# A change to a kernel

A Trainium2 kernel in raw Bass. Each change is traced through the code before it is run; then its result is given, and at the end why.

## The inputs

From the reference program:

~~~python
D_MODEL = 1024
BATCH = 1
SEQ = 256
DEPTH = 1
N_META = 16
EPS = 1e-6
D_HY = 512
HY_GROUPS = 8
HY_SHORT = 3
HY_EMB = 33
HY_BANDS = (HY_EMB - 1) // 2
HY_FFN = 64
HY_TARGET = 1e-2
HY_DECAY_HI = 0.3
HY_DECAY_LO = 1.5
D_RG = 1024
RG_HEADS = 8
RG_HEAD_DIM = D_RG // RG_HEADS
RG_CONV = 4
RG_C = 8.0
PEER_HEADS = 8
N_KEYS = 128
N_EXPERTS = N_KEYS * N_KEYS
D_KEY = 256
D_HALF = D_KEY // 2
PEER_TOPK = 16
PEER_CHUNK = 16
D_IN = 3 * D_HY + 2 * D_RG + 2 * D_MODEL
DEPTH_2 = 2
N_A = DEPTH_2 // 2
N_B = DEPTH_2 - N_A
HEAD_DIM = 64
CHUNK = 128
N_SG = 12
SG_WIDTH = N_SG * HEAD_DIM
DIL_PAIRS = ((128, 1), (512, 4), (2048, 16))
HEADS_PER_DIL = 4
N_DIL_HEADS = HEADS_PER_DIL * len(DIL_PAIRS)
DIL_Q_WIDTH = N_DIL_HEADS * HEAD_DIM
DIL_OUT_WIDTH = HEADS_PER_DIL * HEAD_DIM
N_MEM = 256
MEM_HEADS = 4
MEM_WIDTH = MEM_HEADS * HEAD_DIM
N_EXPERTS_2 = 16
N_EXPERT_GROUPS = 4
EXPERTS_PER_GROUP = N_EXPERTS_2 // N_EXPERT_GROUPS
TOP_K = 2
D_EXPERT = 1024
MOE_BLOCK = 128
def setup_inputs(seed=0):
    out = dict(first_inputs(seed))
    for name, value in second_inputs(seed + 1).items():
        if name != "x":
            out[name + "_2"] = value
    return out
def setup_inputs(seed=0):
    import zlib
    import numpy as np
    out = dict(_drawn_inputs(seed))
    spreads = {}
    factors = {'rg_gate_b': 4.338, 'sg_ln_g_2': 8.0, 'sg_ln_b_2': 8.0, 'hy_freq': 2.734}
    for name, (base, spread) in spreads.items():
        noise = np.random.default_rng([zlib.crc32(name.encode()), seed]).standard_normal(out[name].shape)
        drawn = base * np.exp(spread * noise) if base else spread * noise
        out[name] = __import__('jax').numpy.asarray(drawn.astype(out[name].dtype))
    for name, factor in factors.items():
        out[name] = (out[name] * factor).astype(out[name].dtype)
    return out
~~~

## The kernel

This version passes the check below. Parts that the changes do not touch are left out, as marked.

~~~python
import math
from contextlib import ExitStack
import numpy as np
import concourse.bass as bass
from concourse import mybir
F32 = mybir.dt.float32
U32 = mybir.dt.uint32
ALU = mybir.AluOpType
ACT = mybir.ActivationFunctionType
X_AXIS = mybir.AxisListType.X
P = 128
D = 1024
DC = D // P
T = 256
TT = T // P
NM = 16
L = T + NM
EPS = 1e-6
D_HY = 512
HT = D_HY // P
# ... lines 21 to 40 left out
HD = 64
MEM_H = 4
MEM_W = MEM_H * HD
MEM_PAIRS = MEM_H // 2
DILS = ((128, 1), (512, 4), (2048, 16))
HPD = 4
N_DH = HPD * len(DILS)
NE = 16
NGRP = 4
EPG = NE // NGRP
ALPHA = 4 ** 0.25
# ... lines 52 to 65 left out
class Room:
    def __init__(self, total, at=0):
        self.total, self.at = total, at
    def take(self, n):
        o = self.at
        self.at += n
        assert self.at <= self.total, (self.at, self.total)
        return o
# ... lines 74 to 76 left out
    def by(self, ins, eng=None):
# ... lines 78 to 85 left out
def keep_busy(pe, bank, ident, n):
    for _ in range(n):
        pe.matmul(bank[:, 0:P], ident, ident, start=True, stop=True)
# ... lines 89 to 93 left out
        cut = K.cut
        self.K, self.tile, self.out = K, tile, out
        self.turn_banks, self.query_bank, self.score_banks = turn_banks, query_bank, score_banks
        self.p_banks, self.value_bank = p_banks, value_bank
        self.XT = cut(xt, P, DC, P)
# ... lines 99 to 107 left out
        K, t = self.K, self.tile
# ... lines 109 to 118 left out
        K = self.K
# ... lines 120 to 131 left out
        K = self.K
# ... lines 133 to 140 left out
        K = self.K
# ... lines 142 to 154 left out
        K = self.K
# ... lines 156 to 168 left out
        K = self.K
# ... lines 170 to 184 left out
def front_stage(K):
    nc, cut, bank, sem, d, ident, H = K.nc, K.cut, K.bank, K.sem, K.dram, K.ident, K.h_res
# ... lines 187 to 192 left out
    HALF = P // 2
    SLOTS_FIRST, SLOTS_ALL, PICKS_FIRST = 8, 12, 48
    LATE_TILES = PROJ_TILES - T_G2
    at = Room(K.cols)
# ... lines 197 to 206 left out
    SM = cut(at.take(290), P, 290)
# ... lines 208 to 235 left out
    HID = cut(hids, P, L)
# ... lines 237 to 247 left out
    SS, RSTD = SM[:, 280:283], SM[:, 284:287]
# ... lines 249 to 253 left out
    S = [cut(base, P, PH, 2, NKEYS) for base in (th, tail + DC * T)]
# ... lines 255 to 258 left out
    XT = [cut(base, P, DC, P) for base in (gatew + 2 * D, tail + 2 * DC * T)]
# ... lines 260 to 292 left out
    PSS, PMS, PROOT, NEG, FSS = few[:, 0:4], few[:, 4:6], few[:, 6:8], few[:, 8:9], few[:, 10:12]
    WARM = few[:, 12:13]
# ... lines 295 to 300 left out
    QUERIES = ((0, 0, 0, 2, 4, 5), (0, 0, 2, 4, 6, 7)) + tuple(
# ... lines 302 to 306 left out
    MEMORY = [(layer, kind, i) for layer in range(2) for kind in range(2) for i in range(2)]
# ... lines 308 to 315 left out
    uses, last = [0] * SLOTS_ALL, [None] * SLOTS_ALL
# ... lines 317 to 322 left out
        last[s] = j
    def scored(u):
        t, h = u // PH, u % PH
        for g, (qt, k, lo, hi, _, _) in enumerate(QUERIES):
# ... lines 327 to 336 left out
    s_sq, s_root, s_nT, s_turn = sem("mix_squares"), sem("mix_root"), sem("mix_nT"), sem("mix_turned")
# ... lines 338 to 346 left out
    s_sg, s_u, s_utm, s_ut = sem("mix_gelu"), sem("mix_u"), sem("mix_u_turned"), sem("mix_u_tok")
# ... lines 348 to 358 left out
    s_h, s_route, s_zero = sem("peer_h"), sem("peer_route_step"), sem("peer_sum_zero")
    s_memw = [sem(f"peer_memory_{kind}_in") for kind in ("and_key_weights", "value_weights")]
    s_kvm, s_kv = sem("peer_memory_mm"), sem("peer_memory_keys_values")
    K.s_win_q, K.s_a0 = K.lasting_sem("att0_win_q_in"), K.lasting_sem("att0_tile0_gate_mm")
    s_win_a = sem("att0_win_a_in")
    K.s_win = {n: K.lasting_sem(f"att0_win_{n}_in") for n in "bc"}
# ... lines 365 to 367 left out
    with nc.Block() as block:
# ... lines 369 to 463 left out
        def _(act):
# ... lines 465 to 479 left out
            def tile_out(n):
# ... lines 481 to 487 left out
                else:
                    t, m = divmod(n - T_G2, LATE_TILES)
                    a.activation(G2[:, m, t * P:(t + 1) * P], bank[n % 2][:, 0:P], ACT.Sigmoid,
                                 bias=col("pbias", T_G2 + m)).then_inc(s_ev, 1)
# ... lines 492 to 566 left out
            def root(t):
                for n in range(2):
                    act.wait_ge(s_res, 2 * t + n + 1)
                    a.activation(JUNK[t][:, n, :], H[:, t, n * 512:(n + 1) * 512], ACT.Square,
                                 accum_out=PSS[:, 2 * t + n:2 * t + n + 1]).then_inc(s_psq, 1)
                act.wait_ge(s_pms, t + 1)
                a.activation(PROOT[:, t:t + 1], PMS[:, t:t + 1], ACT.Sqrt).then_inc(s_proot, 1)
            def turned(t):
                for n in range(2):
                    act.wait_ge(s_tr, 2 * t + n + 1)
                    a.activation(XT[t][:, 4 * n:4 * n + 4, :], bank[TURN_BANKS[t][n]][:, :].rearrange("p (a b) -> p a b", a=4),
                                 ACT.Copy).then_inc(s_xt, 1)
            def queries_out(g):
                t, k, lo, hi, b, _ = QUERIES[g]
# ... lines 581 to 584 left out
            def scores_out(g):
                t, k, lo, hi, _, b = QUERIES[g]
                act.wait_ge(s_sm, g + 1)
                a.activation(S_FLAT[t][:, k * 512 + lo * P:k * 512 + hi * P], bank[b][:, lo * P:hi * P], ACT.Copy).then_inc(s_s, 1)
            def memory_out(j):
                layer, kind, i = MEMORY[j]
# ... lines 591 to 598 left out
            def final_squares(t):
                act.wait_ge(s_s, NQ)
                act.wait_ge(s_kvm, NM_JOBS)
                for n in range(2):
                    act.wait_ge(s_h, 2 * t + n + 1)
                    a.activation(PROD[:, n * 512:(n + 1) * 512], H[:, t, n * 512:(n + 1) * 512], ACT.Square,
                                 accum_out=PSS[:, 2 * t + n:2 * t + n + 1]).then_inc(s_psq, 1)
# ... lines 606 to 670 left out
        def _(te):
# ... lines 672 to 689 left out
            def turn_chunk(c):
                if c >= 3:
                    chunk_ready(c - 3)
                cs = slice(c * P, (c + 1) * P)
# ... lines 694 to 804 left out
            def turn(t):
                te.wait_ge(s_xf, t + 1)
                for c in range(DC):
                    m = pe.transpose(bank[TURN_BANKS[t][c // 4]][:, c % 4 * P:(c % 4 + 1) * P], XF[t][:, c * P:(c + 1) * P], ident)
                    if c % 4 == 3:
                        m.then_inc(s_tr, 1)
            def queries(g):
                t, k, lo, hi, b, _ = QUERIES[g]
# ... lines 813 to 821 left out
            def scores(g):
                t, k, lo, hi, _, b = QUERIES[g]
# ... lines 824 to 829 left out
            def memory(j):
                layer, kind, i = MEMORY[j]
# ... lines 832 to 876 left out
            for u in range(UNITS):
# ... lines 878 to 881 left out
                for k in range(0, R, 2):
# ... lines 883 to 889 left out
                    for half in range(2):
                        for j, banks in ((0, STRAIGHT), (1, CROSSED)):
                            row = SLOT[slot_of[u * R + k + j]]
                            for lo in (0, HALF):
                                to = HALF - lo if j else lo
# ... lines 895 to 928 left out
        def _(ve):
            ch = Count(K.s_dve)
            ch.n = K.dve_n
            def do(ins):
                ch.by(ins, ve)
# ... lines 934 to 1023 left out
            def rg_scan(dr):
                ve.wait_ge(s_mu, dr + 1)
                first = 0 if dr == 0 else L - 1
# ... lines 1027 to 1103 left out
            def step(ins):
                steps.by(ins, ve)
# ... lines 1106 to 1217 left out
ROUTE_COLS = 800
KV_COLS = ROUTE_COLS + 4 * 512
WIN_Q = KV_COLS
# ... lines 1221 to 1228 left out
class Router:
    def __init__(self, K, sem, at, layer, turn_banks, logit_bank, idle_bank, x_turned):
        cut = K.cut
        self.K, self.layer = K, layer
        self.turn_banks, self.logit_bank, self.idle_bank, self.XT = turn_banks, logit_bank, idle_bank, x_turned
# ... lines 1234 to 1269 left out
        K = self.K
# ... lines 1271 to 1293 left out
    def scalar_turned(self, act, a, t):
        for n in range(2):
            act.wait_ge(self.s_mm, TURNED_MM + 2 * t + n + 1)
            a.activation(self.XT[:, 4 * n:4 * n + 4, t * P:(t + 1) * P],
                         self.K.bank[self.turn_banks[2 * t + n]][:, :].rearrange("p (a b) -> p a b", a=4),
                         ACT.Copy).then_inc(self.s_xt, 1)
    def scalar_exps(self, act, a):
        K = self.K
        act.wait_ge(self.s_vec, LOGITS_READ)
        for t in range(TT):
            a.activation(K.PRB[:, t, :], self.LGT[:, t, :], ACT.Exp, bias=K.NM_[:, t:t + 1],
                         accum_out=K.SUMS[:, t:t + 1]).then_inc(self.s_xt, 1)
    def vector_logits(self, ve, do, v, mean, rstd):
        K = self.K
# ... lines 1308 to 1314 left out
        v.tensor_reduce(K.NM_, self.LGT, X_AXIS, ALU.max, negate=True).then_inc(self.s_vec, 1)
    def vector_choose(self, ve, do, v):
        K = self.K
# ... lines 1318 to 1349 left out
        K = self.K
# ... lines 1351 to 1353 left out
def gating_stage(K):
    nc, cut, bank, d, ident, H = K.nc, K.cut, K.bank, K.dram, K.ident, K.h_res
# ... lines 1356 to 1358 left out
    CW = SG_W + MEM_W
    CC = CW // P
    GC = SG_W // P
    GATED = (2, 3, 6)
    OUT = ((4, 5), (0, 1))
# ... lines 1364 to 1370 stand in the diff
    MIX = cut(low.take(TT * CW), P, TT, CW)
    SCR = cut(low.take(D), P, D)
    SGO = cut(low.take(SG_W), P, SG_W)
    stats_at = low.take(128)
    stats = cut(stats_at, P, 128)
    MEAN, SS, RSTD = (stats[:, 32 + 4 * n:34 + 4 * n] for n in range(3))
    PART = stats[:, 66:70]
    GMEAN, GSS, GRSTD = (stats[:, 48 + 4 * n:50 + 4 * n] for n in range(3))
    WARM = stats[:, 64:65]
    SGB = stats[:, 72:72 + N_SG]
    at = Room(moe_base(K, 9), moe_base(K, 10))
    pt = at.take(CC * T)
    MIXT = cut(pt, P, CC, T)
    router = Router(K, sem, low, 0, (2, 3, 6, 7), 4, 0, cut(at.take(DC * T), P, DC, T))
    assert moe_base(K, 4) <= WIN_A and XT_1 + DC * P <= K.cols
    WIN = {"a": cut(WIN_A, P, DC, 512), "b": cut(WIN_B, P, DC, 512), "c": cut(WIN_C, P, DC, 512)}
    at = Room(moe_base(K, 5), moe_base(K, 6))
    sb, qt = at.take(MEM_H * T), at.take(MEM_PAIRS * P)
    heads = MemoryHeads(K, lambda name: sem("tile1_" + name), 1, XT_1, qt, sb, pt, stats_at, cut(MIX_MEM[1], P, MEM_W),
                        (4, 5), 7, (4, 5), (6, 7), 2)
    XT = [cut(XT_0, P, DC, P), heads.XT]
    SGW = cut(at.take(N_SG * P), P, N_SG, P)
    at = Room(moe_base(K, 6), moe_base(K, 7))
    UG = cut(at.take(TT * 2 * SG_W), P, TT, 2 * SG_W)
    SGG = cut(at.take(SG_W), P, SG_W)
    at = Room(moe_base(K, 7), moe_base(K, 9))
    WO = cut(at.take(CC * D), P, CC, D)
    CENT = MIX
    GV = UG[:, :, SG_W:]
    CENTG = MIX[:, :, 0:SG_W]
    K.s_moe_w = [K.lasting_sem(f"moe0_w{i}_in") for i in range(MOE_SLOTS)]
# ... lines 1402 to 1406 left out
    s_sgw, s_sgp, s_wo, s_par = (sem(n + "_in") for n in ("gate_weights", "gate_params", "wout", "norm_params"))
# ... lines 1408 to 1411 left out
    s_res, s_mean, s_sq, s_var, s_root = (sem(n) for n in ("residual", "mean", "squares", "variance", "root"))
    s_zero = sem("zero")
    with nc.Block() as block:
        @block.sync
        def _(sp):
# ... lines 1417 to 1420 left out
            sp.dma_start(SGG, d["sg_ln_g"].partition_broadcast(P)).then_inc(s_sgp, 16)
            sp.dma_start(SGO, d["sg_ln_b"].partition_broadcast(P)).then_inc(s_sgp, 16)
            sp.dma_start(WO, rows("w_out0", CC)).then_inc(s_wo, 16)
            sp.wait_ge(heads.s_mm, HQ_MM)
            sp.dma_start(LG, d["ln1_g"][0].partition_broadcast(P)).then_inc(s_par, 16)
            sp.dma_start(LB, d["ln1_b"][0].partition_broadcast(P)).then_inc(s_par, 16)
            def experts(*slots):
                for i in slots:
                    moe_load(K, sp, 0, i, 0).then_inc(K.s_moe_w[i], 16)
# ... lines 1430 to 1441 left out
        def _(pool):
# ... lines 1443 to 1449 left out
        def _(act):
# ... lines 1451 to 1458 left out
            def gate_squares(t):
                act.wait_ge(s_gmean, t + 1)
                a.activation(SCR[:, 0:SG_W], GV[:, t, :], ACT.Square, bias=GMEAN[:, t:t + 1],
                             accum_out=GSS[:, t:t + 1]).then_inc(s_gsq, 1)
# ... lines 1463 to 1497 left out
        def _(te):
# ... lines 1499 to 1565 left out
        def _(ve):
            ch = Count(K.s_dve)
            ch.n = K.dve_n
            def do(ins):
                ch.by(ins, ve)
# ... lines 1571 to 1614 left out
            ve.wait_ge(s_par, 32)
            do(v.memset(K.GS8, -BIG))
            for t in range(TT):
                for n in range(2):
                    ve.wait_ge(s_om, 2 * t + n + 1)
                    o = H[:, t, n * 512:(n + 1) * 512]
                    v.tensor_tensor_reduce(o, o, bank[OUT[t][n]][:, :], 1.0, 0.0, ALU.add, ALU.add,
                                           PART[:, 2 * t + n:2 * t + n + 1]).then_inc(s_res, 1)
                ve.wait_ge(s_res, 2 * t + 2)
                do(v.tensor_tensor(MEAN[:, t:t + 1], PART[:, 2 * t:2 * t + 1], PART[:, 2 * t + 1:2 * t + 2], ALU.add))
                v.tensor_scalar(MEAN[:, t:t + 1], MEAN[:, t:t + 1], -1.0 / D, None, ALU.mult).then_inc(s_mean, 1)
            ve.wait_ge(s_mean, TT)
            for t in range(TT):
                do(v.scalar_tensor_tensor(CENT[:, t, :], H[:, t, :], MEAN[:, t:t + 1], LG, ALU.add, ALU.mult))
            ve.wait_ge(s_sq, TT)
            v.tensor_scalar(SS, SS, 1.0 / D, LN_EPS, ALU.mult, ALU.add).then_inc(s_var, 1)
            ve.wait_ge(s_root, 1)
            do(v.reciprocal(RSTD, RSTD))
            router.vector_logits(ve, do, v, MEAN, RSTD)
            do(v.scalar_tensor_tensor(H[:, 0, :], CENT[:, 0, :], RSTD[:, 0:1], LB, ALU.mult, ALU.add))
            router.vector_choose(ve, do, v)
            do(v.scalar_tensor_tensor(H[:, 1, :], CENT[:, 1, :], RSTD[:, 1:2], LB, ALU.mult, ALU.add))
# ... lines 1637 to 1645 stand in the diff
    def sem(name):
        return K.sem(f"att1_{name}")
    HEADS = N_DH + MEM_H
    PAIRS = HEADS // 2
    DPAIRS = N_DH // 2
    CW = HPD * HD + MEM_W
    CC = CW // P
    VW = N_DH * HD // 2
    SCORES, TURNED, VALUES = (2, 3), (4, 5), (6, 7)
    MEM_COLS = HPD * HD
    OUT = ((2, 3), (0, 1))
    MIX_CHUNKS, MIX_BANKS = ((2, 3), (0, 1)), (0, 4)
    MKT, MV = K.MKT[1], K.MV[1]
    at = Room(moe_base(K, 4), moe_base(K, 6))
# ... lines 1660 to 1676 stand in the diff
    PB, CENT = cut(pb, P, 2, TT * T), cut(pb, P, TT, D)
    PT = cut(at.take(2 * 4 * P), P, 2, 4, P)
    MIX = cut(at.take(TT * CW), P, TT, CW)
    LG = cut(at.take(D), P, D)
    LB = cut(at.take(D), P, D)
    stats = cut(at.take(400), P, 400)
    NEGM, LSUM, RL = (stats[:, 64 * n:64 * n + TT * HEADS].rearrange("p (t h) -> p t h", t=TT) for n in range(3))
    MEAN, SS, RSTD, WARM = stats[:, 200:202], stats[:, 202:204], stats[:, 204:206], stats[:, 206:207]
    PART = stats[:, 208:212]
    router = Router(K, sem, at, 1, (4, 5, 6, 7), 0, 2, cut(oall, P, DC, T))
    low, lex, lsm = (stats[:, 224 + 24 * n:248 + 24 * n] for n in range(3))
    K.s_moe_w = [K.lasting_sem(f"moe1_w{i}_in") for i in range(MOE_SLOTS)]
# ... lines 1689 to 1700 left out
    s_wo, s_par = sem("wout_in"), sem("norm_params_in")
    s_pm, s_pj = sem("proj_mm"), sem("proj")
    s_sm, s_sc, s_sb, s_ex, s_tm, s_pt, s_vm = (sem(n) for n in (
# ... lines 1704 to 1706 left out
    s_res, s_mean, s_sq, s_var, s_root = (sem(n) for n in ("residual", "mean", "squares", "variance", "root"))
# ... lines 1708 to 1710 left out
    def keys_of(h, t):
        here = [n for n, (tile, k) in enumerate(blocks(h)) if tile == t]
        return slice(here[0] * P, (here[-1] + 1) * P)
    with nc.Block() as block:
        @block.sync
        def _(sp):
# ... lines 1717 to 1720 left out
            sp.dma_start(LG, d["ln1_g"][1].partition_broadcast(P)).then_inc(s_par, 16)
            sp.dma_start(LB, d["ln1_b"][1].partition_broadcast(P)).then_inc(s_par, 16)
            def experts(*slots):
# ... lines 1724 to 1741 stand in the diff
            K.clear_stale(pool)
            router.gpsimd(pool, nc.gpsimd, K.IOTA)
        @block.scalar
        def _(act):
            def leave(kind, i):
# ... lines 1747 to 1754 left out
                a.activation(dst, src, ACT.Copy).then_inc(s_pj, 1)
            def exps(p):
                for h in (2 * p, 2 * p + 1):
# ... lines 1758 to 1760 left out
                    for t in range(TT):
                        ks = keys_of(h, t)
                        act.wait_ge(s_sb, TT * n + t + 1)
                        a.activation(PB[:, h % 2, ks], SB[:, h % 2, ks], ACT.Exp, bias=NEGM[:, t, h:h + 1],
                                     accum_out=LSUM[:, t, h:h + 1]).then_inc(s_ex, 1)
            def turned(p):
                for h in (2 * p, 2 * p + 1):
                    n, there = len(blocks(h)), place(h)
                    act.wait_ge(s_tm, there + 1)
                    if there >= 2:
                        act.wait_ge(s_vm, there - 1)
                    a.activation(PT[:, h % 2, 0:n, :], bank[TURNED[h % 2]][:, 0:n * P].rearrange("p (a b) -> p a b", a=n),
                                 ACT.Copy).then_inc(s_pt, 1)
            def mix_turned(n):
                act.wait_ge(s_mt, n + 1)
                a.activation(MIXT[n], bank[MIX_BANKS[n]][:, :].rearrange("p (a b) -> p a b", a=2),
                             ACT.Copy).then_inc(s_mixt, 1)
# ... lines 1778 to 1793 left out
            for t in range(TT):
                router.scalar_turned(act, a, t)
                act.wait_ge(s_mean, t + 1)
                if t:
                    act.wait_ge(s_sq, t)
                a.activation(SCR, H[:, t, :], ACT.Square, bias=MEAN[:, t:t + 1], accum_out=SS[:, t:t + 1]).then_inc(s_sq, 1)
            act.wait_ge(s_var, 1)
            a.activation(RSTD, SS, ACT.Sqrt).then_inc(s_root, 1)
# ... lines 1802 to 1804 left out
        def _(te):
            def project(kind, i):
# ... lines 1807 to 1817 left out
                for c in range(DC):
                    if kind == "v":
                        to, left, right = b[:, 0:VW], XT[:, c, i // 2 * P:(i // 2 + 1) * P], WV[:, c, i % 2 * VW:(i % 2 + 1) * VW]
                    else:
                        to, left, right = b[:, 0:T], (WK if kind == "k" else WIN)[:, c, cols], XT[:, c, :]
# ... lines 1823 to 1836 left out
            def turn(p):
                for h in (2 * p, 2 * p + 1):
                    te.wait_ge(s_ex, TT * place(h) + TT)
                    if place(h) >= 2:
                        te.wait_ge(s_pt, place(h) - 1)
                    for n in range(len(blocks(h))):
                        m = pe.transpose(bank[TURNED[h % 2]][:, n * P:(n + 1) * P], PB[:, h % 2, n * P:(n + 1) * P], ident)
                    m.then_inc(s_tm, 1)
# ... lines 1845 to 1907 left out
        def _(ve):
            ch = Count(K.s_dve)
            ch.n = K.dve_n
            def do(ins):
                ch.by(ins, ve)
            def highest(p):
                for h in (2 * p, 2 * p + 1):
# ... lines 1915 to 1919 left out
                    if h < N_DH:
                        v.scalar_tensor_tensor(SB[:, h % 2, 0:n], bank[SCORES[h % 2]][:, 0:n], ATT_SCALE, BIAS[:, h, :],
                                               ALU.mult, ALU.add).then_inc(s_sc, 1)
                    else:
                        v.tensor_scalar(SB[:, h % 2, 0:n], bank[SCORES[h % 2]][:, 0:n], ATT_SCALE, None, ALU.mult).then_inc(s_sc, 1)
                    ve.wait_ge(s_sc, there + 1)
# ... lines 1926 to 1931 left out
            v.memset(SS, 0.0).then_inc(s_zero, 1)
# ... lines 1933 to 1989 left out
            ve.wait_ge(s_par, 32)
            do(v.memset(K.GS8, -BIG))
            for t in range(TT):
                for n in range(2):
                    ve.wait_ge(s_om, 2 * t + n + 1)
                    o = H[:, t, n * 512:(n + 1) * 512]
                    v.tensor_tensor_reduce(o, o, bank[OUT[t][n]][:, :], 1.0, 0.0, ALU.add, ALU.add,
                                           PART[:, 2 * t + n:2 * t + n + 1]).then_inc(s_res, 1)
                ve.wait_ge(s_res, 2 * t + 2)
                do(v.tensor_tensor(MEAN[:, t:t + 1], PART[:, 2 * t:2 * t + 1], PART[:, 2 * t + 1:2 * t + 2], ALU.add))
                v.tensor_scalar(MEAN[:, t:t + 1], MEAN[:, t:t + 1], -1.0 / D, None, ALU.mult).then_inc(s_mean, 1)
            ve.wait_ge(s_mean, TT)
            for t in range(TT):
                do(v.scalar_tensor_tensor(CENT[:, t, :], H[:, t, :], MEAN[:, t:t + 1], LG, ALU.add, ALU.mult))
            ve.wait_ge(s_sq, TT)
            v.tensor_scalar(SS, SS, 1.0 / D, LN_EPS, ALU.mult, ALU.add).then_inc(s_var, 1)
            ve.wait_ge(s_root, 1)
            do(v.reciprocal(RSTD, RSTD))
            router.vector_logits(ve, do, v, MEAN, RSTD)
            do(v.scalar_tensor_tensor(H[:, 0, :], CENT[:, 0, :], RSTD[:, 0:1], LB, ALU.mult, ALU.add))
            router.vector_choose(ve, do, v)
            do(v.scalar_tensor_tensor(H[:, 1, :], CENT[:, 1, :], RSTD[:, 1:2], LB, ALU.mult, ALU.add))
# ... lines 2012 to 2018 stand in the diff
    return K.cols - slots * DC * 512
def moe_slot(K, i):
    return K.cut(moe_base(K, i + 1), P, DC // 2, 2, 512)
def moe_load(K, sp, layer, i, pair):
    name, h = MOE_STEPS[i // 2]
    src = K.dram[name][layer * NE + pair * 2 + h:layer * NE + pair * 2 + h + 1, :, i % 2, :]
    return sp.dma_start(moe_slot(K, (pair * HALVES + i) % MOE_SLOTS), src.rearrange("o p (c j n) -> p (o c) j n", j=2, n=512))
def moe_stage(K, layer):
    nc, cut, bank, d, ident, H = K.nc, K.cut, K.bank, K.dram, K.ident, K.h_res
    v, a, pe = nc.vector, nc.scalar, nc.tensor
    last_layer = layer == 1
    def sem(name):
        return K.sem(f"moe{layer}_{name}")
    C = P // 2
    PAIRS = NE // 2
    STEPS = MOE_STEPS
    NS = len(STEPS)
    AHEAD = MOE_SLOTS
    LAPS = [len(range(k, PAIRS * HALVES, AHEAD)) for k in range(AHEAD)]
# ... lines 2038 to 2053 stand in the diff
    XT = next_turned(K)
    IOTA, RK, GT, TMPA, TMPB, RS = K.IOTA, K.RK, K.GT, K.TMPA, K.TMPB, K.RS
    CNT, NPF, NPASS, NSTEPS = K.CNT, K.NPF, K.NPASS, K.NSTEPS
    FIRST_FREE = PAIRS * HALVES - (AHEAD - 2)
    s_w = K.s_moe_w
    s_par, s_np = sem("params_in"), sem("passes")
# ... lines 2060 to 2066 stand in the diff
    if not last_layer:
        K.s_att_w = [K.lasting_sem(f"att1_{n}_weights_in") for n in ("value", "key", "query")]
# ... lines 2069 to 2075 stand in the diff
            for e in range(PAIRS):
                if before_last and e == PAIRS - 1:
                    before_last()
                body(q, e)
            if epilogue:
                epilogue(q * PAIRS + (PAIRS - 1))
        def load():
            eng.wait_ge(s_np, 1)
            loaded.append(eng.value_load(NPASS[0:1, 0:1], min_val=1, max_val=PASSES))
        loaded = []
        one_pass(0, load)
# ... lines 2087 to 2119 stand in the diff
            if last_layer:
                for t in range(TT):
                    sp.wait_ge(s_fin, t + 1)
                    sp.dma_start(K.out[t * P:(t + 1) * P, :], H[:, t, :]).then_inc(s_out, 16)
                sp.wait_ge(s_out, 16 * TT)
        @block.gpsimd
        def _(pool):
            K.clear_stale(pool)
        @block.scalar
        def _(act):
# ... lines 2130 to 2162 stand in the diff
            if not last_layer:
                for t in range(TT):
                    for n in range(2 - t):
                        act.wait_ge(s_xt, 2 * t + n + 1)
                        a.activation(XT[:, 4 * n:4 * n + 4, t * P:(t + 1) * P],
# ... lines 2168 to 2190 stand in the diff
                                      RING[s % AHEAD][:, c % (DC // 2), j, :], start=(c == 0), stop=(c == DC - 1))
                    if c % (DC // 2) == DC // 2 - 1:
# ... lines 2193 to 2233 stand in the diff
        def _(ve):
            ch = Count(K.s_dve)
            ch.n = K.dve_n
            def do(ins):
                ch.by(ins, ve)
            full = [P, TT, NE]
            def at_col(x):
                return slice(x, x + 1) if isinstance(x, int) else bass.ds(x, 1)
# ... lines 2242 to 2245 left out
                                        None, ALU.is_equal).then_inc(s_pk, 1)
            def prologue(m):
                since(ve, s_xm, m * 2)
                build(m)
# ... lines 2250 to 2257 stand in the diff
                for q in range(PASSES):
                    do(v.tensor_tensor(GT[:, :, q * NE:(q + 1) * NE], TMPB, RS.unsqueeze(2).to_broadcast(full), ALU.mult))
                for q in range(1, PASSES):
                    do(v.tensor_scalar(RK[:, :, q * NE:(q + 1) * NE], TMPA, 1.0 + q * C, None, ALU.subtract))
                do(v.tensor_reduce(CNT, bank[7][:, 2 * NE:3 * NE], X_AXIS, ALU.max))
                do(v.tensor_scalar(NPF, CNT, C + 0.5, 1.0, ALU.is_gt, ALU.add))
                for q in range(2, PASSES):
                    do(v.scalar_tensor_tensor(NPF, CNT, q * C + 0.5, NPF, ALU.is_gt, ALU.add))
# ... lines 2266 to 2277 stand in the diff
                for t in range(TT):
                    for j in range(2):
                        v.tensor_scalar(PG[:, t, j * C:(j + 1) * C], IOTA[:, 0:C], RK[:, t, at_col(n * 2 + j)],
                                        GT[:, t, at_col(n * 2 + j)], ALU.is_equal, ALU.mult).then_inc(s_pg, 1)
                if not last:
                    ve.wait_ge(s_xm, n * 2 + 2)
                    build(n + 1)
                since(ve, s_htm, n * 2)
                for b in range(2):
# ... lines 2287 to 2313 stand in the diff
                ve.wait_ge(s_root, t + 1)
                do(v.reciprocal(RSTD[:, t:t + 1], RSTD[:, t:t + 1]))
# ... lines 2316 to 2322 stand in the diff
def moe_stage_1(K):
    moe_stage(K, 1)
STAGES = (front_stage, gating_stage, moe_stage_0, dilated_stage, moe_stage_1)
def build(nc, dram, out):
    with ExitStack() as ctx:
        K = Kit()
        K.nc, K.dram, K.out = nc, dram, out
        K.lasting_sem = lambda name: ctx.enter_context(nc.semaphore(name))
        K.bank = [ctx.enter_context(nc.psum_tensor(f"bank{i}", [P, 512], F32)) for i in range(8)]
        K.h_res = ctx.enter_context(nc.sbuf_tensor("h_res", [P, TT, D], F32))
        K.ident = ctx.enter_context(nc.sbuf_tensor("ident", [P, P], F32))[:, :]
        K.cols = 50900
        arena = ctx.enter_context(nc.sbuf_tensor("arena", [P, K.cols], F32))
        def cut(at, p, *shape):
            n = math.prod(shape)
            ap = arena[0:p, at:at + n]
            names = "abcd"[:len(shape)]
            if len(shape) == 1:
                return ap
            return ap.rearrange(f"p ({' '.join(names)}) -> p {' '.join(names)}", **dict(zip(names, shape)))
# ... lines 2343 to 2345 left out
        K.cut, K.clear_stale = cut, clear_stale
        route = Room(ROUTE_COLS)
        K.IOTA = cut(route.take(P), P, P)
        K.RK, K.GT = (cut(route.take(TT * PASSES * NE), P, TT, PASSES * NE) for _ in range(2))
        K.PRB, K.MSK, K.SEL, K.OH, K.TMPA, K.TMPB = (cut(route.take(TT * NE), P, TT, NE) for _ in range(6))
        K.PAIR = cut(route.take(8 * 6), P, 8, 6)
        K.GS8, K.M8, K.E8F, K.G8 = (cut(route.take(16), P, TT, 8) for _ in range(4))
        K.E8, K.GI8 = (cut(route.take(16), P, TT, 8).bitcast(U32) for _ in range(2))
        K.NM_, K.SUMS, K.RS, K.GRPF = (cut(route.take(2), P, 2) for _ in range(4))
        K.CNT, K.NPF = (cut(route.take(1), P, 1) for _ in range(2))
        K.NPASS, K.NSTEPS, K.NMORE = (cut(route.take(1), P, 1).bitcast(U32) for _ in range(3))
        kv = Room(KV_COLS, ROUTE_COLS)
        K.MKT, K.MV = [None] * 2, [None] * 2
        for layer in (1, 0):
            K.MKT[layer] = cut(kv.take(2 * T), P, 2, T)
            K.MV[layer] = cut(kv.take(2 * MEM_W), P, 2, MEM_W)
        K.WIN_Q = cut(WIN_Q, P, DC, MEM_W)
        K.s_ident = K.lasting_sem("identity_then_iota")
        K.s_dve = K.lasting_sem("dve_chain")
        K.dve_n = 0
        K.stale = []
# ... lines 2367 to 2400 left out
def kernel(**inputs):
# ... lines 2402 to 2456 left out
    dram = {k[3:]: nc.dram_tensor(k, x.shape, _mybir.dt.from_np(x.dtype), kind="ExternalInput").ap() for k, x in arrays.items()}
# ... lines 2458 to 2461 left out
~~~

## The check

Each version is built for the chip and then run in the instruction-level simulator with its race detector on. The run must end, and the outputs must be finite and agree with the reference within bounds. A version can fail by a data race, a semaphore race, a deadlock, NaN or inf, wrong values, a read of memory that it has not written, or a refusal by the build. The simulator fills memory that was never written with NaN and refuses most reads of bytes that still belong to an earlier tile. The race detector takes semaphore waits and drains, with what follows from them, as order. Queue order serves between TensorE's matmuls and transposes, except in the row-tile case below; on another engine it does not order a compute instruction's write after an earlier compute instruction's read, whatever the distance. It also counts as data races, when nothing orders them, two engines on one PSUM bank and 32-partition quadrant, reads included; two matmuls from different row tiles of one tiling mode into one bank and quadrant; and two Pool instructions in which different Q7 cores both read or both write the same 16 partitions, the cores being counted from each operand's start partition. A wait on an engine's compute instruction covers its earlier compute instructions. Most reads of SBUF or PSUM bytes last written under another tensor's name are refused, padding included.

## Change 1, to the kernel above

~~~diff
--- before.py
+++ after.py
@@ -1364,7 +1364,7 @@
     CHUNKS = {"a": (512, 1024), "b": (1024, 1536), "c": (0, 512)}
     MIX_ORDER = ((6, 7), (4, 5), (0, 1), (2, 3))
     MIX_BANKS = (7, 2, 7, 2)
-    low = Room(moe_base(K, MOE_SLOTS), WIN_Q)
+    low = Room(moe_base(K, EARLY_SLOTS), WIN_Q)
     LG = cut(low.take(D), P, D)
     LB = cut(low.take(D), P, D)
     assert low.at == MIX_AT
@@ -1637,9 +1637,9 @@
             router.vector_ranks(ve, do, v)
             K.dve_n = ch.n
 def dilated_weights(K):
-    return [K.cut(moe_base(K, slots), P, DC, w) for slots, w in ((8, N_DH * HD), (2, N_DH * HD), (4, N_DH * HD + MEM_W))]
+    return [K.cut(moe_base(K, slots), P, DC, w) for slots, w in ((10, N_DH * HD), (2, N_DH * HD), (4, N_DH * HD + MEM_W))]
 def next_turned(K):
-    return K.cut(moe_base(K, 8) + DC * N_DH * HD, P, DC, T)
+    return K.cut(moe_base(K, 10) + DC * N_DH * HD, P, DC, T)
 def dilated_stage(K):
     nc, cut, bank, d, ident, H = K.nc, K.cut, K.bank, K.dram, K.ident, K.h_res
     v, a, pe = nc.vector, nc.scalar, nc.tensor
@@ -1660,17 +1660,17 @@
     BIAS = cut(at.take(N_DH * (P + T)), P, N_DH, P + T)
     QT = cut(at.take(PAIRS * T), P, PAIRS, T)
     KT = cut(at.take(DPAIRS * T), P, DPAIRS, T)
-    at = Room(moe_base(K, 8), moe_base(K, 9))
+    at = Room(moe_base(K, 6), moe_base(K, 7))
     WO = cut(at.take(CC * D), P, CC, D)
     XT = next_turned(K)
     WV, WK, WIN = dilated_weights(K)
-    at = Room(moe_base(K, 9), moe_base(K, 10))
+    at = Room(moe_base(K, 7), moe_base(K, 8))
     vv = at.take(TT * N_DH * HD)
     VV = cut(vv, P, TT, N_DH * HD)
     oall = at.take(DC * T)
     MIXT = [cut(at.take(2 * T), P, 2, T), cut(vv, P, 2, T)]
     OALL = cut(oall, P, TT, N_DH, HD)
-    at = Room(moe_base(K, MOE_SLOTS), ROUTE_COLS + 2 * T + 2 * MEM_W)
+    at = Room(moe_base(K, EARLY_SLOTS), ROUTE_COLS + 2 * T + 2 * MEM_W)
     sb = at.take(2 * TT * T)
     SB, SCR = cut(sb, P, 2, TT * T), cut(sb, P, D)
     pb = at.take(2 * TT * T)
@@ -1724,18 +1724,18 @@
                 for i in slots:
                     moe_load(K, sp, 1, i, 0).then_inc(K.s_moe_w[i], 16)
             sp.wait_ge(s_pm, VALUE_JOBS)
-            experts(7)
+            experts(9)
             sp.wait_ge(s_pm, job("k", DPAIRS - 1) + 1)
             experts(0, 1)
             sp.wait_ge(s_pm, len(JOBS))
-            experts(2, 3, 6)
+            experts(2, 3, 8)
             sp.wait_ge(s_sm, HEADS)
             sp.wait_ge(s_sc, HEADS)
             experts(4, 5)
             sp.wait_ge(s_om, 4)
-            experts(8)
+            experts(6)
             sp.wait_ge(router.s_mm, LOGITS_MM + TT)
-            experts(9)
+            experts(7)
         @block.gpsimd
         def _(pool):
             router.gpsimd_loads(pool)
@@ -2012,7 +2012,8 @@
             router.vector_ranks(ve, do, v)
             K.dve_n = ch.n
 MOE_STEPS = (("w_gate", 0), ("w_gate", 1), ("w_up", 0), ("w_up", 1), ("w_down", 0), ("w_down", 1))
-MOE_SLOTS = 10
+MOE_SLOTS = 11
+EARLY_SLOTS = 10
 PASSES = 2 * T // P
 HALVES = 2 * len(MOE_STEPS)
 def moe_base(K, slots):
@@ -2038,16 +2039,16 @@
     at = Room(moe_base(K, AHEAD), ROUTE_COLS + 2 * T + 2 * MEM_W)
     RING = [moe_slot(K, i) for i in range(AHEAD)]
     XE = cut(at.take(DC * P), P, DC, P)
-    SG = cut(at.take(D), P, D)
-    HS = cut(at.take(D), P, D)
+    HID = cut(at.take(D), P, D)
     HT = cut(at.take(DC * P), P, DC, P)
-    YE = cut(at.take(D), P, D)
     PK = cut(at.take(TT * P), P, TT, P)
     PG = cut(at.take(TT * P), P, TT, P)
     PGT = cut(at.take(T), P, T)
-    Y = cut(at.take(TT * D), P, TT, D)
-    LB, LG = XE.rearrange("p c n -> p (c n)"), HS
-    CENT = H
+    Y_BANKS = ((4, 5), (6, 7))
+    after = Room(moe_base(K, AHEAD - 1), moe_base(K, AHEAD))
+    LB, LG = (cut(after.take(D), P, D) for _ in range(2))
+    CENT = cut(after.take(TT * D), P, TT, D)
+    SQUARES = HID
     stats = cut(at.take(12), P, 12)
     MEAN, SS, RSTD = (stats[:, 2 * n:2 * n + 2] for n in range(3))
     PART, WARM = stats[:, 6:10], stats[:, 10:11]
@@ -2060,7 +2061,7 @@
     s_pk, s_pg, s_xm, s_xe, s_step, s_sg, s_h = (sem(n) for n in (
         "pack", "pack_gated", "xe_mm", "xe", "step_mm", "silu", "hidden"))
     s_htm, s_ht, s_pgm, s_pgt, s_ye, s_sc, s_acc = (sem(n) for n in (
-        "hidden_turned", "hiddenT", "pack_turned", "packT", "ye", "add_back_mm", "added"))
+        "hidden_turned", "hiddenT", "pack_turned", "packT", "ye", "add_back_mm", "residual_scaled_and_added"))
     s_fin, s_out = sem("result"), sem("out")
     s_zero, s_mean, s_sq, s_var, s_root = (sem(n) for n in ("statistics_zero", "mean", "squares", "variance", "root"))
     s_xt = sem("next_x_turned")
@@ -2069,7 +2070,7 @@
     def since(eng, s, count):
         if not (isinstance(count, int) and count <= 0):
             eng.wait_ge(s, count)
-    def visits(eng, body, prologue=None, epilogue=None, behind=None):
+    def visits(eng, body, prologue=None, epilogue=None):
         def one_pass(q, before_last=None):
             if prologue:
                 prologue(q * PAIRS)
@@ -2087,33 +2088,28 @@
         passes = loaded[0]
         with eng.If_ne(eng.lower_val(passes - 1), 0):
             with eng.Fori(1, passes) as q:
-                if behind:
-                    behind(q * PAIRS - 1)
                 one_pass(q)
     with nc.Block() as block:
         @block.sync
         def _(sp):
             def load(q, e):
-                for i in range(AHEAD if isinstance(q, int) and e == 0 else 0, HALVES):
+                for i in range(EARLY_SLOTS if isinstance(q, int) and e == 0 else 0, HALVES):
                     s = e * HALVES + i
+                    if isinstance(q, int) and s < AHEAD:
+                        moe_load(K, sp, layer, i, e).then_inc(s_w[s], 16)
+                        continue
                     used = s - AHEAD if s >= AHEAD else s + (LAPS[s] - 1) * AHEAD - PAIRS * HALVES
                     since(sp, s_step, q * (PAIRS * HALVES) + (used + 1))
                     moe_load(K, sp, layer, i, e).then_inc(s_w[s % AHEAD], 16)
             visits(sp, load)
             more = sp.value_load(K.NMORE[0:1, 0:1], min_val=0, max_val=PASSES - 1)
-            def norm_params():
-                sp.wait_ge(s_step, more * (PAIRS * HALVES) + (PAIRS * HALVES - 4))
-                sp.dma_start(LB, d["ln2_b"][layer].partition_broadcast(P)).then_inc(s_par, 16)
-                sp.wait_ge(s_htm, more * (PAIRS * 2) + PAIRS * 2)
-                sp.dma_start(LG, d["ln2_g"][layer].partition_broadcast(P)).then_inc(s_par, 16)
-            if last_layer:
-                norm_params()
+            sp.wait_ge(s_step, more * (PAIRS * HALVES) + (PAIRS * HALVES - (AHEAD - 3)))
+            sp.dma_start(LG, d["ln2_g"][layer].partition_broadcast(P)).then_inc(s_par, 16)
+            sp.dma_start(LB, d["ln2_b"][layer].partition_broadcast(P)).then_inc(s_par, 16)
             if not last_layer:
                 steps = sp.value_load(NSTEPS[0:1, 0:1], min_val=FIRST_FREE, max_val=FIRST_FREE + (PASSES - 1) * (PAIRS * HALVES))
                 names = ("w_v", "w_k", "w_in1")
-                for n, (to, name, later) in enumerate(zip(dilated_weights(K), names, (0, 4, 6))):
-                    if n == 1:
-                        norm_params()
+                for n, (to, name, later) in enumerate(zip(dilated_weights(K), names, (0, 3, 5))):
                     sp.wait_ge(s_step, steps + later if later else steps)
                     src = d[name].rearrange("(c p) n -> p c n", p=P) if n == 2 else d[name][0].rearrange("p (c n) -> p c n", c=DC)
                     sp.dma_start(to, src).then_inc(K.s_att_w[n], 16)
@@ -2130,33 +2126,37 @@
             def packed(m):
                 for b in range(2):
                     act.wait_ge(s_xm, m * 2 + (b + 1))
-                    a.activation(XE[:, 4 * b:4 * b + 4, :], bank[4 + b][:, :].rearrange("p (a b) -> p a b", a=4),
+                    a.activation(XE[:, 4 * b:4 * b + 4, :], bank[b][:, :].rearrange("p (a b) -> p a b", a=4),
                                  ACT.Copy).then_inc(s_xe, 1)
             def visit(q, e):
                 n, last = q * PAIRS + e, e == PAIRS - 1
-                since(act, s_h, n * 2)
+                def turned(b):
+                    act.wait_ge(s_htm, n * 2 + (b + 1))
+                    a.activation(HT[:, 4 * b:4 * b + 4, :], bank[2 + b][:, :].rearrange("p (a b) -> p a b", a=4),
+                                 ACT.Copy).then_inc(s_ht, 1)
+                since(act, s_sc, n * 4)
                 for b in range(2):
                     act.wait_ge(s_step, n * HALVES + (2 * b + 2))
-                    a.activation(SG[:, b * 512:(b + 1) * 512], bank[b][:, :], ACT.Silu).then_inc(s_sg, 1)
+                    a.activation(HID[:, b * 512:(b + 1) * 512], bank[b][:, :], ACT.Silu).then_inc(s_sg, 1)
+                turned(0)
                 if not last:
                     packed(n + 1)
-                for b in range(2):
-                    act.wait_ge(s_htm, n * 2 + (b + 1))
-                    a.activation(HT[:, 4 * b:4 * b + 4, :], bank[6 + b][:, :].rearrange("p (a b) -> p a b", a=4),
-                                 ACT.Copy).then_inc(s_ht, 1)
+                turned(1)
                 act.wait_ge(s_pgm, n + 1)
-                a.activation(PGT, bank[6][:, 0:T], ACT.Copy).then_inc(s_pgt, 1)
+                a.activation(PGT, bank[2][:, 0:T], ACT.Copy).then_inc(s_pgt, 1)
                 for b in range(2):
                     act.wait_ge(s_step, n * HALVES + (2 * b + 10))
-                    a.activation(YE[:, b * 512:(b + 1) * 512], bank[4 + b][:, :], ACT.Copy).then_inc(s_ye, 1)
+                    a.activation(HID[:, b * 512:(b + 1) * 512], bank[b][:, :], ACT.Copy).then_inc(s_ye, 1)
             visits(act, visit, packed)
             act.wait_ge(s_zero, 1)
             a.activation(WARM, WARM, ACT.Sqrt)
+            more = act.value_load(K.NMORE[0:1, 0:1], min_val=0, max_val=PASSES - 1)
+            act.wait_ge(s_sc, more * (PAIRS * 4) + PAIRS * 4)
             for t in range(TT):
                 act.wait_ge(s_mean, t + 1)
                 if t:
                     act.wait_ge(s_sq, t)
-                a.activation(SG, Y[:, t, :], ACT.Square, bias=MEAN[:, t:t + 1], accum_out=SS[:, t:t + 1]).then_inc(s_sq, 1)
+                a.activation(SQUARES, H[:, t, :], ACT.Square, bias=MEAN[:, t:t + 1], accum_out=SS[:, t:t + 1]).then_inc(s_sq, 1)
             for t in range(TT):
                 act.wait_ge(s_var, t + 1)
                 a.activation(RSTD[:, t:t + 1], SS[:, t:t + 1], ACT.Sqrt).then_inc(s_root, 1)
@@ -2168,23 +2168,28 @@
                                      bank[4 + 2 * t + n][:, :].rearrange("p (a b) -> p a b", a=4), ACT.Copy)
         @block.tensor
         def _(te):
-            def pack(m, ye_used):
+            def pack(m, sg_done, ye_done):
                 te.wait_ge(s_pk, m * 4 + 4)
-                since(te, s_ye, ye_used)
+                since(te, s_sg, sg_done)
+                since(te, s_ye, ye_done)
                 for c in range(DC):
                     for t in range(TT):
-                        x = pe.matmul(bank[4 + c // 4][:, c % 4 * P:(c % 4 + 1) * P], H[:, t, c * P:(c + 1) * P],
+                        x = pe.matmul(bank[c // 4][:, c % 4 * P:(c % 4 + 1) * P], H[:, t, c * P:(c + 1) * P],
                                       PK[:, t, :], start=(t == 0), stop=(t == TT - 1))
                     if c % 4 == 3:
                         x.then_inc(s_xm, 1)
-            def add_back(n):
-                for k in range(4):
-                    pe.matmul(bank[k][:, :], PGT[:, k // 2 * P:(k // 2 + 1) * P], YE[:, k % 2 * 512:(k % 2 + 1) * 512],
-                              start=True, stop=True).then_inc(s_sc, 1)
-            def step(q, e, i, operand, b):
+            def add_back(n, h):
+                te.wait_ge(s_ye, n * 2 + (h + 1))
+                for t in range(TT):
+                    pe.matmul(bank[Y_BANKS[t][h]][:, :], PGT[:, t * P:(t + 1) * P], HID[:, h * 512:(h + 1) * 512],
+                              start=isinstance(n, int) and n == 0, stop=True).then_inc(s_sc, 1)
+            def step(q, e, i, operand, b, s_op, used, between=None):
                 for c in range(DC):
                     s = e * HALVES + 2 * i + c // (DC // 2)
+                    if c == DC // 2 and between:
+                        between()
                     if c % (DC // 2) == 0:
+                        te.wait_ge(s_op, used + (c // (DC // 2) + 1))
                         te.wait_ge(s_w[s % AHEAD], q * (LAPS[s % AHEAD] * 16) + (s // AHEAD * 16 + 16))
                     for j in range(2):
                         x = pe.matmul(bank[b][j * C:(j + 1) * C, :], operand[:, c, j * C:(j + 1) * C],
@@ -2193,41 +2198,46 @@
                         x.then_inc(s_step, 1)
             def visit(q, e):
                 n, first, last = q * PAIRS + e, e == 0, e == PAIRS - 1
-                te.wait_ge(s_xe, n * 2 + 2)
-                te.wait_ge(s_acc, n * 4 + (TT if first else TT - 4))
-                for i in range(4):
-                    step(q, e, i, XE, i)
-                if not last:
-                    pack(n + 1, n * 2)
+                def turn(b):
+                    te.wait_ge(s_h, n * 2 + (b + 1))
+                    for c in range(4):
+                        x = pe.transpose(bank[2 + b][:, c * P:(c + 1) * P], HID[:, (4 * b + c) * P:(4 * b + c + 1) * P], ident)
+                    x.then_inc(s_htm, 1)
+                since(te, s_ye, n * 2)
+                step(q, e, 0, XE, 0, s_xe, n * 2)
+                if not first:
+                    te.wait_ge(s_pgt, n)
+                    for h in range(2):
+                        add_back(n - 1, h)
+                step(q, e, 1, XE, 1, s_xe, n * 2)
                 since(te, s_pgt, n)
                 since(te, s_ht, n * 2)
-                for b in range(2):
-                    te.wait_ge(s_h, n * 2 + (b + 1))
-                    for c in range(4):
-                        x = pe.transpose(bank[6 + b][:, c * P:(c + 1) * P], HS[:, (4 * b + c) * P:(4 * b + c + 1) * P], ident)
-                    x.then_inc(s_htm, 1)
-                if not first:
-                    te.wait_ge(s_ye, n * 2)
-                    add_back(n - 1)
+                for i in range(2, 4):
+                    step(q, e, i, XE, i, s_xe, n * 2)
+                turn(0)
+                if not last:
+                    pack(n + 1, n * 2 + 2, n * 2)
+                turn(1)
                 te.wait_ge(s_pg, n * 4 + 4)
-                te.wait_ge(s_ht, n * 2 + 2)
-                pe.transpose(bank[6][:, 0:P], PG[:, 0, :], ident)
-                pe.transpose(bank[6][:, P:T], PG[:, 1, :], ident).then_inc(s_pgm, 1)
+                te.wait_ge(s_ht, n * 2 + 1)
+                pe.transpose(bank[2][:, 0:P], PG[:, 0, :], ident)
+                pe.transpose(bank[2][:, P:T], PG[:, 1, :], ident).then_inc(s_pgm, 1)
+                te.wait_ge(s_sg, n * 2 + 2)
                 te.wait_ge(s_xe, n * 2 + (2 if last else 4))
-                for h in range(2):
-                    step(q, e, 4 + h, HT, 4 + h)
+                step(q, e, 4, HT, 0, s_ht, n * 2)
+                def first_half():
+                    te.wait_ge(s_pgt, n + 1)
+                    add_back(n, 0)
+                step(q, e, 5, HT, 1, s_ht, n * 2, first_half if last else None)
             def finish(n):
-                te.wait_ge(s_ye, n * 2 + 2)
-                te.wait_ge(s_pgt, n + 1)
-                te.wait_ge(s_acc, n * 4 + TT)
-                add_back(n)
-            keep_busy(pe, bank[0], ident, 8)
-            visits(te, visit, lambda m: pack(m, m * 2), finish)
+                add_back(n, 1)
+            keep_busy(pe, bank[7], ident, 8)
+            visits(te, visit, lambda m: pack(m, m * 2, m * 2), finish)
             if not last_layer:
                 for t in range(TT):
                     te.wait_ge(s_fin, t + 1)
                     for c in range(DC):
-                        x = pe.transpose(bank[4 + 2 * t + c // 4][:, c % 4 * P:(c % 4 + 1) * P], H[:, t, c * P:(c + 1) * P], ident)
+                        x = pe.transpose(bank[Y_BANKS[t][c // 4]][:, c % 4 * P:(c % 4 + 1) * P], H[:, t, c * P:(c + 1) * P], ident)
                         if c % 4 == 3:
                             x.then_inc(s_xt, 1)
         @block.vector
@@ -2250,8 +2260,6 @@
                 if isinstance(m, int):
                     after_first()
             def after_first():
-                for t in range(TT):
-                    v.tensor_scalar(Y[:, t, :], H[:, t, :], ALPHA, None, ALU.mult).then_inc(s_acc, 1)
                 do(v.tensor_tensor(TMPB, K.PRB, K.MSK, ALU.mult))
                 do(v.tensor_reduce(RS, TMPB, X_AXIS, ALU.add))
                 do(v.reciprocal(RS, RS))
@@ -2266,12 +2274,6 @@
                 do(v.tensor_scalar(NSTEPS, NPF, float(PAIRS * HALVES), float(PAIRS * HALVES - FIRST_FREE), ALU.mult, ALU.subtract))
                 do(v.tensor_scalar(K.NMORE, NPF, 1.0, None, ALU.subtract))
                 v.tensor_copy(NPASS, NPF).then_inc(s_np, 1)
-            def add(m):
-                ve.wait_ge(s_acc, m * 4 + TT)
-                for k in range(4):
-                    ve.wait_ge(s_sc, m * 4 + (k + 1))
-                    o = Y[:, k // 2, k % 2 * 512:(k % 2 + 1) * 512]
-                    v.tensor_tensor(o, o, bank[k][:, :], ALU.add).then_inc(s_acc, 1)
             def visit(q, e):
                 n, first, last = q * PAIRS + e, e == 0, e == PAIRS - 1
                 since(ve, s_pgm, n)
@@ -2287,27 +2289,29 @@
                     ve.wait_ge(s_step, n * HALVES + (2 * b + 6))
                     ve.wait_ge(s_sg, n * 2 + (b + 1))
                     cs = slice(b * 512, (b + 1) * 512)
-                    v.tensor_tensor(HS[:, cs], SG[:, cs], bank[2 + b][:, :], ALU.mult).then_inc(s_h, 1)
-                if not first:
-                    add(n - 1)
+                    v.tensor_tensor(HID[:, cs], HID[:, cs], bank[2 + b][:, :], ALU.mult).then_inc(s_h, 1)
             do(v.memset(WARM, 1.0))
             v.memset(stats[:, 0:10], 0.0).then_inc(s_zero, 1)
-            visits(ve, visit, prologue, behind=add)
+            visits(ve, visit, prologue)
             more = ve.value_load(K.NMORE[0:1, 0:1], min_val=0, max_val=PASSES - 1)
+            ve.wait_ge(s_xm, more * (PAIRS * 2) + PAIRS * 2)
+            for t in range(TT):
+                v.tensor_scalar(H[:, t, :], H[:, t, :], ALPHA, None, ALU.mult).then_inc(s_acc, 1)
             ve.wait_ge(s_zero, 1)
+            ve.wait_ge(s_acc, TT)
+            for n in range(2):
+                for t in range(TT):
+                    ve.wait_ge(s_sc, more * (PAIRS * 4) + (PAIRS * 4 - 3 + 2 * n + t))
+                    do(v.tensor_copy(PART[:, 2 * t + n:2 * t + n + 1], MEAN[:, t:t + 1]))
+                    o = H[:, t, n * 512:(n + 1) * 512]
+                    do(v.tensor_tensor_reduce(o, o, bank[Y_BANKS[t][n]][:, :], 1.0, 0.0, ALU.add, ALU.add, PART[:, 2 * t + n:2 * t + n + 1]))
+                    if n:
+                        do(v.tensor_tensor(MEAN[:, t:t + 1], PART[:, 2 * t:2 * t + 1], PART[:, 2 * t + 1:2 * t + 2], ALU.add))
+                        v.tensor_scalar(MEAN[:, t:t + 1], MEAN[:, t:t + 1], -1.0 / D, None, ALU.mult).then_inc(s_mean, 1)
             ve.wait_ge(s_par, 32)
-            ve.wait_ge(s_acc, more * (PAIRS * 4) + (PAIRS * 4 - 4 + TT))
-            for t in range(TT):
-                for n in range(2):
-                    ve.wait_ge(s_sc, more * (PAIRS * 4) + (PAIRS * 4 - 3 + 2 * t + n))
-                    do(v.tensor_copy(PART[:, 2 * t + n:2 * t + n + 1], MEAN[:, t:t + 1]))
-                    o = Y[:, t, n * 512:(n + 1) * 512]
-                    do(v.tensor_tensor_reduce(o, o, bank[2 * t + n][:, :], 1.0, 0.0, ALU.add, ALU.add, PART[:, 2 * t + n:2 * t + n + 1]))
-                do(v.tensor_tensor(MEAN[:, t:t + 1], PART[:, 2 * t:2 * t + 1], PART[:, 2 * t + 1:2 * t + 2], ALU.add))
-                v.tensor_scalar(MEAN[:, t:t + 1], MEAN[:, t:t + 1], -1.0 / D, None, ALU.mult).then_inc(s_mean, 1)
             for t in range(TT):
                 ve.wait_ge(s_mean, t + 1)
-                do(v.scalar_tensor_tensor(CENT[:, t, :], Y[:, t, :], MEAN[:, t:t + 1], LG, ALU.add, ALU.mult))
+                do(v.scalar_tensor_tensor(CENT[:, t, :], H[:, t, :], MEAN[:, t:t + 1], LG, ALU.add, ALU.mult))
                 ve.wait_ge(s_sq, t + 1)
                 v.tensor_scalar(SS[:, t:t + 1], SS[:, t:t + 1], 1.0 / D, LN_EPS, ALU.mult, ALU.add).then_inc(s_var, 1)
             for t in range(TT):
@@ -2316,7 +2320,7 @@
                 v.scalar_tensor_tensor(H[:, t, :], CENT[:, t, :], RSTD[:, t:t + 1], LB, ALU.mult, ALU.add).then_inc(s_fin, 1)
             if not last_layer:
                 ve.wait_ge(s_xt, 2 * TT)
-                v.tensor_copy(XT[:, 4:8, P:T], bank[7][:, :].rearrange("p (a b) -> p a b", a=4))
+                v.tensor_copy(XT[:, 4:8, P:T], bank[Y_BANKS[1][1]][:, :].rearrange("p (a b) -> p a b", a=4))
             K.dve_n = ch.n
 def moe_stage_0(K):
     moe_stage(K, 0)
~~~

### Trace

1. Hunks in the diff's order:
   - Gating: `low` is bounded by `EARLY_SLOTS` (10).
   - Dilated: `WV` and `XT` move to `moe_base(K, 10)`, `WO` to slot 6, `VV`/`OALL` to slot 7, and the early expert loads are renumbered.
   - `MOE_SLOTS` becomes 11.
   - MoE buffers: `SG`, `HS`, `YE` become one `HID`. `Y` is replaced by banks 4 to 7 (`Y_BANKS`). `LG`, `LB`, `CENT` go into ring slot 10.
   - Sync: loads of slot 10, norm parameters, next weights.
   - Scalar: pack reads banks 0/1, turned hidden reads banks 2/3, `PGT` reads bank 2, the expert result reads banks 0/1.
   - Tensor: new order, accumulating `add_back`, and `keep_busy` on bank 7 instead of bank 0.
   - Vector: `add` and the `Y` scaling go; `H` is scaled at the end and PSUM is added in.

2. Space. `moe_base` is 50900 − slots·4096, so base(11) = 5844, base(10) = 9940, base(8) = 18132. The MoE `at` starts at 800 + 512 + 512 = 1824 and has 4020 columns. It takes `XE` 1024, `HID` 1024, `HT` 1024, `PK` 256, `PG` 256, `PGT` 256, stats 12 = 3852. That leaves 168 columns (672 bytes). The `after` room is 4096 columns and takes 1024 + 1024 + 2048 = 4096 exactly. `WV` at 9940 takes 6144 and `XT` 2048, ending at 18132 = base(8). `WO` fills 4096, and `VV`, `OALL`, `MIXT[0]` take 1536 + 2048 + 512 = 4096. All fit.

3. Ring reuse at the stage's end. There are 96 halves and `FIRST_FREE` = 96 − 9 = 87. Does `w_v` (slots 9 and 8) come after their last reads? Half 85 is slot 8 and half 86 is slot 9; a count of 87 covers both. `w_k` takes slots 1 and 0, last used by halves 89 and 88; 87 + 3 = 90. `w_in1` takes slots 3 and 2, last half 91; 87 + 5 = 92. `LG`/`LB`/`CENT` in slot 10 follow half 87; the wait is 96 − 8 = 88. Each count is exact.

4. First loads. For pass 0, e = 0, `range(EARLY_SLOTS, HALVES)` gives i = 10 and 11. Half 10 has s < 11 and is loaded at once into slot 10. Half 11 takes `used` = 0 and waits for `s_step` 1. With the dilated loads 9, 0, 1, 2, 3, 8, 4, 5, 6, 7, every slot has one first fill.

5. PSUM accumulation. `add_back(0, h)` has start True for t = 0, 1 on banks 4 and 6, then 5 and 7: one start per bank. For n = 1 to 7 and for register n, start is False. The PSUM page of the Trainium skill says a matmul without the first flag adds where the bit is set; all 128 partitions and 512 columns were set by n = 0. Nothing else writes those banks until `finish`, so the sums hold.

6. `s_sc` counts. Each n gives 4: (t0,h0), (t1,h0), (t0,h1), (t1,h1). The vector tail waits for 32 − 3 + 2n + t = 29, 30, 31, 32, in the same order and on the same banks.

7. `HID` sharing. Does Silu of visit n overwrite an expert result still read by `add_back(n-1)`? `since(act, s_sc, n * 4)` closes it; for n = 1 that is 4. Does the expert result overwrite rows still being turned? It waits for `n * HALVES + 10`, a later TensorE increment than both turns. The in-place vector multiply waits for `s_sg`.

8. Banks 0 to 3, visit n = 1. Step 0 waits for `s_ye` 2, so banks 0 and 1 have been read. Step 2 waits for `s_pgt` 1 and `s_ht` 2, so banks 2 and 3 have been read. `turn(0)` waits for `s_h` 3, after the vector's read of bank 2. `pack(2, 4, 2)` waits for `s_sg` 4. The `PG` transposes wait for `s_ht` 3. Step 4 waits for `s_xe` 6. Step 5 writes bank 1 after the same wait. In the last visit n = 7 no pack occurs, and `s_sg` 16 guards banks 0 and 1. No cycle of waits appears.

9. `keep_busy(pe, bank[7], ident, 8)` heads the TensorE block with no wait. It runs eight matmuls into `bank[:, 0:P]`, that is bank 7, columns 0 to 127, all partitions. Is bank 7 live then? In `after_first` the vector engine still runs the untouched line `do(v.tensor_reduce(CNT, bank[7][:, 2 * NE:3 * NE], X_AXIS, ALU.max))`, reading columns 32 to 47 of bank 7. So the bank carries the router's counts into this stage. The old call wrote bank 0, and bank 7's first old write was the turned hidden state, after `s_h`.

10. Does any wait put that read before or after the eight matmuls? On the vector side, the block starts with two memsets. `visits` then calls `prologue(0)`: `since(ve, s_xm, 0)` issues no wait because the count is 0. `build(0)` increments `s_pk` from the vector itself, then `after_first` reads bank 7. The first vector wait on a TensorE semaphore, `s_xm` 2, comes in visit 0, after the read. On the TensorE side, the first wait is `s_pk` 4 inside `pack`, after the eight matmuls. Lines 2242 to 2245 inside `build` are left out, but their visible end is the `s_pk` increment, and TensorE has incremented nothing by then. `pack` in turn waits for `s_pk`, so `build(0)` cannot wait for it.

11. So a TensorE write and a vector read fall on the same bytes of bank 7, in the same quadrants, with no order. The Trainium skill's PSUM page says two engines on one bank and quadrant at once collide and nothing arbitrates. The values suffer as well: if the matmuls land first, columns 32 to 47 hold part of the identity, and `CNT` on partition 0 becomes 0, so `NPF` gives one pass. That alters results only where an expert has more than 64 tokens, so the value effect depends on the data. The lack of order does not.

12. Tail. `H` is scaled after `s_xm` reaches its final count, past the last pack's reads. Squares follow `s_mean`, and `HID` is free after `s_sc` 32. `s_fin` precedes the transposes into banks 4 to 7, whose sums have been read. These close.

13. Forecast: the schedule of `HID`, the ring and the accumulators is consistent. The moved warm-up on bank 7 meets the unchanged read of the router counts with no wait on either side, on every schedule and at the start of the first MoE stage. The race detector should report it before any output is compared.

Verdict before the run: it fails with a data race (chance of passing: 4 in 100).

### Result

The version failed with a data race.

~~~text
PsumBankConflict: PSUM bank conflict (core 0): DVE READ(bank7) and the earlier PE WRITE(bank7) both use PSUM bank 7, partitions 0-31, and nothing orders them: the earlier instruction is PE instruction #2450 and engine DVE is only synchronized with PE instructions through #2442.
Prior Instruction I-9071 :  PE Matmult out=[dt.float32@bank7_set:[[512, 128], [1, 128]]] in=[dt.float32@ident_set:[[128, 128], [1, 128]], dt.float32@ident_set:[[128, 128], [1, 128]]] start_tensor_calc=True stop_tensor_calc=True tile_size=(128, 128) tile_position=(0, 0) 
Current Instruction I-11926 : DVE TensorReduce wait:S[dve_chain]>=158 out=[dt.float32@arena_set+728:[[50900, 128], [1, 1]]] in=[dt.float32@bank7_set+32:[[512, 128], [1, 16]]] op=AluOpType.max axis=AxisListType.X  update:S[dve_chain]++1
~~~

## Trying a fix

Steps 9 to 11 found this fault. DVE instruction I-11926 is the `CNT` reduction at bank 7 column 32; PE instruction #2450 is a warm-up matmul. DVE is ordered only through #2442, eight earlier, matching the eight calls. The warm-up needs a bank without a live reader; bank 0 was its previous, passing place.

~~~diff
--- before.py
+++ after.py
@@ -2232,5 +2232,5 @@
             def finish(n):
                 add_back(n, 1)
-            keep_busy(pe, bank[7], ident, 8)
+            keep_busy(pe, bank[0], ident, 8)
             visits(te, visit, lambda m: pack(m, m * 2, m * 2), finish)
             if not last_layer:
~~~

Bank 0 has no printed reader before the first pack increments `s_xm`, and TensorE queue order puts the warm-up before that pack. The first new write to bank 7 is `add_back(0, 1)`, behind `s_pg` and therefore behind the count read. No count or allocation changes. The remaining risk is a fault in the new `HID`, ring or accumulator schedule that the race hid; their traced waits and space totals close. Chance of passing: 88 in 100.

The patched version stopped with an error in the simulator.

~~~text
RuntimeError: I-9431: start=False matmul into bank4 outside an open accumulation group in that PSUM bank (none started, already stopped, or the data belongs to another group): missing start=True?
~~~

### A second try, on top of the first

The first fault is gone: the run stops no more at bank 7's race, and a second fault it hid shows. I-9431 is a `start=False` matmul into bank4, which belongs to `add_back`: `Y_BANKS[0][0]` is 4. `add_back(0, h)` issues one start and `stop=True` for each bank; from `n` = 1 each matmul has `start=False`, so it meets a group already stopped. The change's `stop=True` is at fault, in banks 4 to 7 alike. A repair can keep each group open until its last add. Inside pass 0 the last visit's `stop` is a Python value, which cannot depend on whether another pass follows. So its two halves move to the first visit of the next pass, or behind `visits`, where `NMORE` fixes the final `n`, and only those calls stop. Merely dropping every stop would leave the vector engine reading open groups.

~~~diff
--- before.py
+++ after.py
@@ -2179,14 +2179,12 @@
                     if c % 4 == 3:
                         x.then_inc(s_xm, 1)
-            def add_back(n, h):
+            def add_back(n, h, close=False):
                 te.wait_ge(s_ye, n * 2 + (h + 1))
                 for t in range(TT):
                     pe.matmul(bank[Y_BANKS[t][h]][:, :], PGT[:, t * P:(t + 1) * P], HID[:, h * 512:(h + 1) * 512],
-                              start=isinstance(n, int) and n == 0, stop=True).then_inc(s_sc, 1)
-            def step(q, e, i, operand, b, s_op, used, between=None):
+                              start=isinstance(n, int) and n == 0, stop=close).then_inc(s_sc, 1)
+            def step(q, e, i, operand, b, s_op, used):
                 for c in range(DC):
                     s = e * HALVES + 2 * i + c // (DC // 2)
-                    if c == DC // 2 and between:
-                        between()
                     if c % (DC // 2) == 0:
                         te.wait_ge(s_op, used + (c // (DC // 2) + 1))
@@ -2206,5 +2204,5 @@
                 since(te, s_ye, n * 2)
                 step(q, e, 0, XE, 0, s_xe, n * 2)
-                if not first:
+                if not (isinstance(n, int) and n == 0):
                     te.wait_ge(s_pgt, n)
                     for h in range(2):
@@ -2226,12 +2224,11 @@
                 te.wait_ge(s_xe, n * 2 + (2 if last else 4))
                 step(q, e, 4, HT, 0, s_ht, n * 2)
-                def first_half():
-                    te.wait_ge(s_pgt, n + 1)
-                    add_back(n, 0)
-                step(q, e, 5, HT, 1, s_ht, n * 2, first_half if last else None)
-            def finish(n):
-                add_back(n, 1)
+                step(q, e, 5, HT, 1, s_ht, n * 2)
             keep_busy(pe, bank[0], ident, 8)
-            visits(te, visit, lambda m: pack(m, m * 2, m * 2), finish)
+            visits(te, visit, lambda m: pack(m, m * 2, m * 2))
+            more = te.value_load(K.NMORE[0:1, 0:1], min_val=0, max_val=PASSES - 1)
+            te.wait_ge(s_pgt, more * PAIRS + PAIRS)
+            for h in range(2):
+                add_back(more * PAIRS + (PAIRS - 1), h, True)
             if not last_layer:
                 for t in range(TT):
~~~

Each bank now has one start at `n` = 0, open adds, and one stop in the final call. Every `n` still gives four `s_sc` counts in the same order, so the Scalar wait `n * 4` and the vector waits 29 to 32 hold. The next pass's pack touches only banks 0 and 1, and `HID` stays live until its add. `NMORE` is written before `s_np`, which TensorE has waited for. The risk is the simulator's treatment of a group open across the loop. Chance of passing: 80 in 100.

The patched version passed the check.

The run confirms the patched version in the simulator, not on a chip. The bank 0 line removes the race; one closing call per half keeps banks 4 to 7 open between adds. The bank 0 line cures a race that a chip could meet. The second edit meets the simulator's rule on open groups; on a chip the stop flag has no observable effect, so there that edit mends no wrong sum and only quiets the check. It gives up `first_half`, the first half's add inside step 5 of each pass's last visit, and delays the last visit's adds. The patched version's several-pass path is not shown to have run; nor was any group hunk tested alone.

## Why change 1 failed

The Trainium skill's PSUM page decides the first fault: two engines on one bank and quadrant need an order. Before the change the warm-up used bank 0, and bank 7's first write waited for `s_h`, which the vector engine raises after its read of the counts.

The second fault is one of flags: the simulator takes `add_back`'s `start=False` matmuls, as this kernel writes them, only inside a group that is started and not yet stopped, so here `stop` belongs on each bank's last add alone. On hardware, that page says, the flag for the last matmul has no observable effect, so those sums would likely be right there.

A chip could be harmed by the first: a collision gives wrong data, and if the warm-up lands before the read, even without overlap, it replaces the counts, so partition 0 reads 0 and only one pass is chosen, which changes the output only where an expert has more than 64 tokens. That result is not run.

The trace in hindsight. The trace reached the first cause, in steps 9 to 11; step 10 decided it by placing the warm-up ahead of `s_pk` and the read ahead of `s_xm`. Recounted and holding: bases 5844, 9940, 18132; 3852 of 4020 columns; thresholds 87, 90, 92, 88; `s_sc` 29 to 32. Step 9 takes bank 7 to hold the counts from the line that reads them, since the router lines that write them are left out, and step 10 names the left-out lines in `build` and argues from the lines around them; the message's #2442 settles the missing order. Step 5 followed the written-bits and the start flags but not `stop=True`, so the second fault went unnamed until the first try's run showed it. Its conclusion that the sums hold, and step 13's that the schedule of the accumulators is consistent, are therefore false for the check.

To carry over. When a warm-up matmul moves to another PSUM bank, look for results an earlier stage left in that bank and for every unchanged read of them, then find a wait or a drain that orders the read against the warm-up. When a bank becomes an accumulator over many calls, follow its stop flag as well as its start flag.
